# A change to a kernel

A Trainium2 kernel in raw Bass for eight cores. Each change is traced through the code before it is run; then its result is given, and at the end why.

## The inputs

From the reference program:

~~~python
D_MODEL = 1024
BATCH = 8
SEQ = 2048
DEPTH = 1
DEC_BATCH = 128
DEC_SEQ = 1
MIX_WIDTH = 2 * D_MODEL
CONV_CH = MIX_WIDTH // 2
CONV_GROUPS = 16
SHORT_CONV_W = 3
SSM_CH = MIX_WIDTH - CONV_CH
SSM_HEAD_DIM = 64
SSM_HEADS = SSM_CH // SSM_HEAD_DIM
SSM_GROUPS = 2
SSM_STATE = 128
SSM_CONV_W = 4
SSM_CHUNK = 128
XBC_CH = SSM_CH + 2 * SSM_GROUPS * SSM_STATE
IN_COLS = 3 * CONV_CH + SSM_CH + XBC_CH + SSM_HEADS
D_FF = 4 * D_MODEL
ALPHA = (2 * DEPTH) ** 0.25
BETA = (8 * DEPTH) ** -0.25
LN_EPS = 1e-5
RMS_EPS = 1e-5
def setup_inputs(seed: int = 0) -> dict:
    key = jax.random.key(seed)
    ks = jax.random.split(key, 32)
    f32 = jnp.float32
    nrm = lambda k, shape, s: jax.random.normal(k, shape, f32) * s
    dt0 = jnp.exp(jax.random.uniform(ks[20], (DEPTH, SSM_HEADS), f32, np.log(1e-3), np.log(1e-1)))
    return {
        'x_prompt': nrm(ks[0], (BATCH, SEQ, D_MODEL), 1.0),
        'x_sample': nrm(ks[1], (DEC_BATCH, DEC_SEQ, D_MODEL), 1.0),
        'state_conv': nrm(ks[2], (DEPTH, DEC_BATCH, SHORT_CONV_W - 1, CONV_CH), 1.0),
        'state_ssm_conv': nrm(ks[3], (DEPTH, DEC_BATCH, SSM_CONV_W - 1, XBC_CH), 1.0),
        'state_ssm': nrm(ks[4], (DEPTH, DEC_BATCH, SSM_HEADS, SSM_HEAD_DIM, SSM_STATE), 0.1),
        'c_prompt': nrm(ks[5], (BATCH, D_MODEL), 1.0),
        'c_sample': nrm(ks[6], (DEC_BATCH, D_MODEL), 1.0),
        'w_ada': nrm(ks[7], (DEPTH, D_MODEL, 6 * D_MODEL), 0.1 * D_MODEL ** -0.5),
        'b_ada': nrm(ks[8], (DEPTH, 6 * D_MODEL), 0.01),
        'w_in': nrm(ks[9], (DEPTH, D_MODEL, IN_COLS), D_MODEL ** -0.5),
        'conv_w': nrm(ks[10], (DEPTH, SHORT_CONV_W, CONV_CH), SHORT_CONV_W ** -0.5),
        'conv_norm_w': 1.0 + nrm(ks[11], (DEPTH, CONV_CH), 0.02),
        'ssm_conv_w': nrm(ks[12], (DEPTH, SSM_CONV_W, XBC_CH), SSM_CONV_W ** -0.5),
        'ssm_conv_b': nrm(ks[13], (DEPTH, XBC_CH), 0.01),
        'dt_bias': dt0 + jnp.log(-jnp.expm1(-dt0)),
        'a_log': jnp.log(jax.random.uniform(ks[14], (DEPTH, SSM_HEADS), f32, 1.0, 16.0)),
        'd_skip': 1.0 + nrm(ks[15], (DEPTH, SSM_HEADS), 0.02),
        'ssm_norm_w': 1.0 + nrm(ks[16], (DEPTH, SSM_CH), 0.02),
        'w_out': nrm(ks[17], (DEPTH, MIX_WIDTH, D_MODEL), BETA * MIX_WIDTH ** -0.5),
        'ln1_g': 1.0 + nrm(ks[18], (DEPTH, D_MODEL), 0.02),
        'ln1_b': nrm(ks[19], (DEPTH, D_MODEL), 0.01),
        'w_up': nrm(ks[21], (DEPTH, D_MODEL, D_FF), D_MODEL ** -0.5),
        'w_down': nrm(ks[22], (DEPTH, D_FF, D_MODEL), BETA * D_FF ** -0.5),
        'ln2_g': 1.0 + nrm(ks[23], (DEPTH, D_MODEL), 0.02),
        'ln2_b': nrm(ks[24], (DEPTH, D_MODEL), 0.01),
    }
~~~

## The kernel

This version passes the check below. Parts that the changes do not touch are left out, as marked.

~~~python
import numpy as np
from contextlib import ExitStack
import concourse.bass as bass
import concourse.mybir as mybir
from concourse.bass_utils import run_bass_kernel_spmd
F32 = mybir.dt.float32
BF16 = mybir.dt.bfloat16
AF = mybir.ActivationFunctionType
ALU = mybir.AluOpType
AX = mybir.AxisListType
T = 2048
NS = 16
NTOK = T + NS
ALPHA = 2.0 ** 0.25
LN_EPS = 1e-5 / (ALPHA * ALPHA)
RMS_EPS = 1e-5
# ... lines 17 to 19 left out
ORDER2 = [(2048, 16), (0, 512), (512, 512), (1024, 512), (1536, 256), (1792, 256)]
V_BADA, V_CW, V_CNW, V_SCW, V_SCB = 0, 48, 72, 80, 128
V_L1G, V_L1B, V_L2G, V_L2B = 140, 148, 156, 164
# ... lines 23 to 30 stand in the diff
def mm(pe, out, pairs):
    last = None
    for i, (l, m) in enumerate(pairs):
        last = pe.matmul(out, lhsT=l, rhs=m, start=(i == 0), stop=(i == len(pairs) - 1))
    return last
def heads(ap):
    return ap.rearrange("p (h x) -> p h x", x=64)
def build_program():
# ... lines 39 to 51 left out
    cst_d = din("consts", [128, NC_])
# ... lines 53 to 61 left out
    with ExitStack() as es:
        sem = lambda n: es.enter_context(nc.semaphore(n))
        sb = lambda n, sh, dt=F32: es.enter_context(nc.sbuf_tensor("s_" + n, sh, dt))
        R1 = sb("R1", [128, 16 * NTOK], BF16)
# ... lines 66 to 68 left out
        vecs = sb("vecs", [128, NV])
        cst = sb("cst", [128, NC_])
# ... lines 71 to 74 left out
        identb = sb("identb", [128, 128], BF16)
        bonesb = sb("bonesb", [128, 128], BF16)
        onesb = sb("onesb", [128, 128], BF16)
        DI = sb("DI", [128, 8, 128], BF16)
        maskb = sb("maskb", [128, 4, 128], BF16)
# ... lines 80 to 92 left out
        xcs = sb("xcs", [128, 12, NS])
        dts = sb("dts", [128, 8, NS])
        small = sb("small", [128, 64])
        psum = es.enter_context(nc.psum_tensor("pb", [128, 4096], F32))
        psumb = psum.bitcast(BF16)
        pb = [psum[:, i * 512:(i + 1) * 512] for i in range(8)]
        pbb = [psumb[:, i * 1024:(i + 1) * 1024] for i in range(8)]
        ymix = R1[:, :].rearrange("p (k t) -> p k t", t=NTOK)
        Uv = U[:, :].rearrange("p (k t) -> p k t", t=NTOK)
        R2b = R2.bitcast(BF16)
        R1f = R1.bitcast(F32)
        Ub32 = U.bitcast(F32)
        r2f = lambda off, n: R2[:, off:off + n]
# ... lines 106 to 112 stand in the diff
            blocks.append(wblk_d[d].rearrange("p (k c) -> p k c", c=256))
            return len(blocks) - 1
        D_ADA, D_XBC, D_Z, D_CONV, D_OUT, D_MLP = 0, 24, 30, 34, 46, 54
        B_ADA = [None] * 8
        B_XBC = [addblk(D_XBC)]
        for n in range(1, 7):
            if n < 6:
                B_XBC.append(addblk(D_XBC + n))
            for _ in range(3 if n < 6 else 1):
                B_ADA.append(addblk(D_ADA + len(B_ADA)))
        B_Z = [addblk(D_Z + c) for c in range(4)]
        B_CONV = [[addblk(D_CONV + 3 * kb + g) for g in range(3)] for kb in range(4)]
        B_OUT = {}
        for cb, h in ((1, 1), (2, 0), (2, 1), (3, 0), (3, 1)):
            B_OUT[cb, h] = addblk(D_OUT + 2 * cb + h)
# ... lines 128 to 131 left out
        SEQ = [(kx, h) for h in range(2) for kx in range(4)] + [(kx, h) for kx in range(4, 12) for h in range(2)]
        LATE = [1 if n >= 5 and n % 4 else 0 for n in range(21)] + [2, 2, 0]
        d_vecs, d_cst, d_cT, d_xs, d_stc, d_stsc, d_wdt = (sem("d_" + n) for n in ("vecs", "cst", "cT", "xs", "stc", "stsc", "wdt"))
        d_w = [sem(f"d_w{i}") for i in range(NSLOT)]
        d_xin = [sem(f"d_xin{i}") for i in range(4)]
        d_ada = [sem(f"d_ada{i}") for i in range(4)]
        d_st = [sem(f"d_st{i}") for i in range(2)]
        d_bc = [sem(f"d_bc{i}") for i in range(3)]
        d_nss = [sem(f"d_nss{i}") for i in range(2)]
        d_out = sem("d_out")
        d_wo = [sem(f"d_wo{i}") for i in range(3)]
        d_x = [sem(f"d_x{i}") for i in range(7)]
        c_act, c_dve = sem("c_act"), sem("c_dve")
        mm_ada, modv, u_act, u_dve, us_ok = sem("mm_ada"), sem("modv"), sem("u_act"), sem("u_dve"), sem("us_ok")
        mm_x, mm_xs, ac0, a_tail, tap, halo, silu, xsc, cs_ok, xcs_ok, l_ns, mm_dt, dts_ok = (
            sem(n) for n in ("mm_x", "mm_xs", "ac0", "a_tail", "tap", "halo", "silu", "xsc", "cs_ok", "xcs_ok", "l_ns", "mm_dt", "dts_ok"))
# ... lines 148 to 154 stand in the diff
        p_g, p_h, p_b, p_q, a_gcs, a_cB, a_sqc, a_rsc, v_pf, v_cA, v_gb, v_ymc, v_cz, l_ncp, l_ncs = (
            sem(n) for n in ("p_g", "p_h", "p_b", "p_q", "a_gcs", "a_cB", "a_sqc", "a_rsc", "v_pf", "v_cA", "v_gb", "v_ymc", "v_cz", "l_ncp", "l_ncs"))
        mm_o, v_xs, v_dns = (sem(n) for n in ("mm_o", "v_xs", "v_dns"))
        LN = [dict((n, sem(f"{n}{j}")) for n in ("v_x", "a_lsq", "p_mean", "p_msq", "v_stat", "a_rstd", "v_ln", "l_ln", "a_ln", "v_sv")) for j in range(2)]
        mm_up, a_rl, v_h, mm_dn, v_res = sem("mm_up"), sem("a_rl"), sem("v_h"), sem("mm_dn"), sem("v_res")
        xin = [x.rearrange("p (k t) -> p k t", t=512) for x in (R1f[:, 0:4096], R1f[:, 4096:8192], r2f(12320, 4096), R1f[:, 12352:16448])]
        ustmp = xcs[:, 0:8, :]
        ada0 = r2b(0, 16384).rearrange("p (b k c) -> p b k c", k=8, c=256)
        BCT = r2b(0, 4 * T).rearrange("p (k t) -> p k t", t=T)
        xps = [psum[:, i * 1024:(i + 1) * 1024] for i in range(3)]
        xac = [r2f(4096 + i * 1024, 1024) for i in range(3)]
        cs1, cs2 = (r2f(11300 + i * 192, 192).rearrange("p (k j) -> p k j", j=NS) for i in range(2))
        seam = lambda kx, d: small[:, 16 + (kx % 2) * 12 + d * 3:16 + (kx % 2) * 12 + d * 3 + d]
        E16 = r2f(10240, 1024)[0:16, :].rearrange("p (h x) -> p h x", x=64)
        dtr = r2f(11264, 16)[0:16, :]
        grp_of = lambda c: min((c - 16) // 6, 4)
        late_ada = lambda c: pb[7][:, 320 + (c - 16 - 6 * grp_of(c)) * 17:337 + (c - 16 - 6 * grp_of(c)) * 17]
        xdt = [R1[:, i * 1024:(i + 1) * 1024] for i in range(2)]
        xTb = R1[:, 2048:3072]
# ... lines 174 to 191 stand in the diff
        DIf = DI.bitcast(F32)[:].rearrange("p k c -> p (k c)")
        maskf = maskb.bitcast(F32)[:].rearrange("p k c -> p (k c)")
        T1s, BCtok = dtf[:, 0:1024], dtf[0:16, 0:512]
# ... lines 195 to 198 left out
        sqs = kj(maskb[:].rearrange("p k c -> p (k c)")[:, 256:384])
        BCb = [stsc[:].rearrange("p a b c -> p (a b c)")[:, 0:512], nscs_sb[:].rearrange("p a b c -> p (a b c)")[:, 0:512]]
        Stb = [r2f(11040 + i * 1024, 1024).rearrange("p (k n) -> p k n", n=128) for i in range(2)]
        pful = [r2f(i * 2052, 2050) for i in range(2)]
        gcs = [r2f(4104 + i * 512, 512) for i in range(2)]
        cA = [r2f(5128 + i * 512, 512) for i in range(3)]
        cB = [r2f(6664 + i * 512, 512) for i in range(2)]
        gbcv = [r2f(7688 + i * 512, 512) for i in range(3)]
        sqb = [r2b(9224 + i * 256, 512) for i in range(3)]
        rsq = [r2f(9992 + i * 512, 512) for i in range(2)]
        ps_s = r2f(11016, 16)
# ... lines 210 to 212 left out
        wo3 = [r2b(13312 + i * 1024, 2048).rearrange("p (k c) -> p k c", c=256) for i in range(3)]
# ... lines 214 to 237 left out
        for (cb, h), b in B_OUT.items():
# ... lines 239 to 258 left out
        def load_blocks(pool, b0, b1):
            for b in range(b0, b1):
                if b >= NSLOT:
                    pool.wait_ge(*used_up[b - NSLOT])
                pool.dma_start(out=wslot(b)[:, :, :], in_=blocks[b]).then_inc(d_w[b % NSLOT], 16)
        def pe_program(pe):
            def modulation(blk0, blk1):
                for c in range(2 * blk0, 2 * blk1):
# ... lines 267 to 269 left out
                    last = mm(pe, late_ada(c), [(col(b, kk, cc), cTb[:, kk, :]) for kk in range(8)])
# ... lines 271 to 273 left out
            for n in range(8):
                if n % 2 == 0:
                    pe.wait_ge(d_ada[n // 2], 16)
                for cc in range(2):
                    c = 2 * n + cc
                    last = mm(pe, pb[5][:, c * 32:c * 32 + 17], [(ada0[:, n, kk, cc * 128:(cc + 1) * 128], cTb[:, kk, :]) for kk in range(8)])
                last.then_inc(mm_ada, 1)
            late = 8
            for n, (kx, h) in enumerate(SEQ):
# ... lines 283 to 288 left out
                for i in (2 * h, 2 * h + 1):
                    if kx == 0:
                        pe.wait_ge(u_act, 4 * (i + 1))
                        pe.wait_ge(u_dve, 4 * (i + 1))
                    last = mm(pe, xps[n % 3][:, (i % 2) * 512:(i % 2 + 1) * 512], [(col(b, kk, cc), Uv[:, kk, i * 512:(i + 1) * 512]) for kk in range(8)])
                last.then_inc(mm_x, 1)
                if n >= 8 and n % 4 == 1 or n == 23:
                    pe.wait_ge(modv, 1 + n // 4 if n < 23 else 7)
                if h == 1:
                    if kx == 0:
                        pe.wait_ge(us_ok, 2)
                    mm(pe, pb[7][:, kx * 16:(kx + 1) * 16], [(col(b, kk, cc), Uv[:, kk, T:NTOK]) for kk in range(8)]).then_inc(mm_xs, 1)
                if n == 4:
                    pe.wait_ge(d_wdt, 16)
                    for c in range(16):
                        mm(pe, pb[6][:, c * 16:(c + 1) * 16], [(Uv[:, kk, c * 128:(c + 1) * 128], wdt[:, kk, :]) for kk in range(8)])
                    mm(pe, pb[6][0:16, 256:272], [(wdt[:, kk, :], Uv[:, kk, T:NTOK]) for kk in range(8)]).then_inc(p_dt, 1)
                if n == 12:
                    pe.wait_ge(ac_dve, 1)
                    pe.wait_ge(dts_ok, 1)
                    mm(pe, pb[6][:, 0:256], [(mle, dta)]).then_inc(p_cum, 1)
                    mm(pe, pb[6][:, 256:512], [(ones, dta)]).then_inc(p_cum, 1)
                if n == 13:
# ... lines 312 to 319 stand in the diff
                    for c in range(8):
                        last = pe.transpose(out=pbb[6][0:48, c * 128:(c + 1) * 128], in_=A3[:, q * 8 + c, :], identity=identb[:])
                    last.then_inc(p_a3, 1)
                if LATE[n]:
                    modulation(late, late + LATE[n])
                    late += LATE[n]
# ... lines 326 to 353 stand in the diff
                last.then_inc(p_z, 1)
            def state(m, g):
                pe.wait_ge(l_xw, m + 1)
                if m + g >= 1:
                    pe.wait_ge(v_sadd, 2 * m + g)
                mm(pe, pb[6][:, :], [(Btok[m % 2][:, g * 128:(g + 1) * 128], xdtw[m % 2][:, g * 512:(g + 1) * 512])]).then_inc(p_st, 1)
            def out_heads(m, g):
# ... lines 361 to 367 stand in the diff
                    pe.matmul(pb[4 + g][:, cs], lhsT=DI[:, kx, :], rhs=ymix[:, 8 + kx, m * 128:(m + 1) * 128], start=True, stop=False)
                    for h2 in range(2):
                        h = 2 * kx + h2
                        hs, ps = slice(h * 64, (h + 1) * 64), slice(h2 * 64, (h2 + 1) * 64)
                        pe.matmul(pb[4 + g][ps, cs], lhsT=xdt[m % 2][:, hs], rhs=Mh[m % 2][:, h, :], start=False, stop=False)
                        last = pe.matmul(pb[4 + g][ps, cs], lhsT=Sbf[:, hs], rhs=CE[m % 2][:, h, :], start=False, stop=True)
                last.then_inc(p_y, 1)
            for c in range(18):
                m = c - 1
                if c < 16:
# ... lines 378 to 383 stand in the diff
                    if c >= 1:
                        pe.wait_ge(v_m, 4 * c)
                    for g in range(2):
                        last = pe.transpose(out=pbb[1][:, 512 + g * 128:512 + (g + 1) * 128], in_=BCT[:, g, ts_], identity=identb[:])
                    last.then_inc(p_bT, 1)
                    if c == 0:
                        pe.wait_ge(modv, 7)
                        pe.wait_ge(dts_ok, 2)
                        pe.wait_ge(xsc, 1)
# ... lines 393 to 424 stand in the diff
                        last = mm(pe, pb[7][:, k * 16:(k + 1) * 16], [(col(B_Z[k // 2], kk, k % 2), Uv[:, kk, T:NTOK]) for kk in range(8)])
                    last.then_inc(p_zs, 1)
# ... lines 427 to 439 stand in the diff
            for s in range(NI + 2):
                if s < NI:
# ... lines 442 to 448 left out
                    mm(pe, pb[s % 2][:, 0:n], [(col(B_CONV[kb][0], kk, cc), Uv[:, kk, t0:t0 + n]) for kk in range(8)]).then_inc(p_g, 1)
                    if s >= 2:
                        pe.wait_ge(v_pf, s - 1)
                    mm(pe, pb[2 + s % 2][:, 0:n], [(col(B_CONV[kb][1], kk, cc), Uv[:, kk, t0:t0 + n]) for kk in range(8)]).then_inc(p_h, 1)
                if 0 <= s - 1 < NI:
# ... lines 454 to 459 left out
                    mm(pe, pb[4 + (s - 1) % 2][:, 0:n], [(col(B_CONV[kb][2], kk, cc), Uv[:, kk, t0:t0 + n]) for kk in range(8)]).then_inc(p_b, 1)
                if 0 <= s - 2 < NI:
# ... lines 462 to 465 left out
                    mm(pe, pb[6 + s % 2][:, 0:n], [(bonesb[:], sqb[(s - 2) % 3][:, 0:n])]).then_inc(p_q, 1)
# ... lines 467 to 476 left out
            for p, (t0, n) in enumerate(ORDER1):
                for kd in range(8):
                    cb, cc = divmod(kd, 2)
# ... lines 480 to 487 left out
                    if p == 0 and kd == 3:
                        pe.wait_ge(sm_act, 7)
                        for gr in range(2):
                            last = mm(pe, pb[7][:, gr * 16:(gr + 1) * 16], [(onesb[:], sqs[:, 4 * gr + kk, :]) for kk in range(4)])
# ... lines 492 to 530 left out
        def act_program(act):
            A = lambda out, in_, func=AF.Copy, **kw: act.activation(out=out, in_=in_, func=func, **kw)
# ... lines 533 to 546 left out
            def silu_of(n):
                kx, h = SEQ[n]
                act.wait_ge(tap, 3 * n + 3)
                if h == 1:
                    act.wait_ge(halo, 6 * kx + 6)
                out = ymix[:, 8 + kx, h * 1024:(h + 1) * 1024] if kx < 8 else BCT[:, kx - 8, h * 1024:(h + 1) * 1024]
                A(out, xac[n % 3], AF.Silu, bias=vecs[:, V_SCB + kx:V_SCB + kx + 1]).then_inc(silu, 1)
            for n, (kx, h) in enumerate(SEQ):
# ... lines 555 to 557 left out
                A(xac[n % 3], xps[n % 3], AF.Copy, scale=vecs[:, V_SCW + 36 + kx:V_SCW + 37 + kx]).then_inc(ac0, 1)
                if h == 0 and kx >= 4:
                    act.wait_ge(halo, 6 * (kx - 3))
                A(small[:, (kx % 4) * 4:(kx % 4) * 4 + 3] if h == 0 else nscp_sb[:, kx, :], xps[n % 3][:, 1021:1024]).then_inc(a_tail, 1)
                if n >= 1:
                    silu_of(n - 1)
                if n == 8:
# ... lines 565 to 567 left out
                    A(spt[1], spt[1], AF.Exp, scale=-1.0).then_inc(sp_act, 1)
                    act.wait_ge(sp_act, 2)
                    A(spt[1], spt[1], AF.Ln, bias=1.0).then_inc(sp_act, 1)
                if n == 14:
                    act.wait_ge(p_cum, 2)
                    A(acs, pb[6][:, 0:256]).then_inc(ac_act, 1)
                    A(dec, pb[6][:, 256:512], AF.Exp).then_inc(ac_act, 1)
# ... lines 575 to 584 stand in the diff
            act.wait_ge(mm_dt, 1)
            A(dts[:].rearrange("p a b -> p (a b)"), pb[7][:, 192:320]).then_inc(dts_ok, 1)
            silu_of(23)
            act.wait_ge(cs_ok, 8)
            A(xcs[:], cs1, AF.Silu).then_inc(xcs_ok, 1)
            def exp_rows(c, q):
                Q = 4 * c + q
                act.wait_ge(p_row, Q + 1)
                if Q >= 2:
                    act.wait_ge(l_ce, Q - 1)
                A(Eq[q % 2], pb[2][:, :].rearrange("p (h s) -> p h s", s=128), AF.Exp).then_inc(a_E, 1)
            def exp_segs(c, q):
                Q = 4 * c + q
                act.wait_ge(p_seg, Q + 1)
                if Q >= 2:
                    act.wait_ge(v_m, Q - 1)
                A(Lq[q % 2], pb[3][:, :].rearrange("p (h s) -> p h s", s=128), AF.Exp).then_inc(a_L, 1)
            def half_tanh(k):
                act.wait_ge(p_z, k + 1)
# ... lines 604 to 613 stand in the diff
                    act.wait_ge(p_ss, m // 2)
# ... lines 615 to 660 stand in the diff
            A(t2s, t2s, AF.Exp, scale=-1.0).then_inc(sm_act, 1)
            act.wait_ge(sm_act, 2)
            A(t2s, t2s, AF.Ln, bias=1.0).then_inc(sm_act, 1)
# ... lines 664 to 670 stand in the diff
                if j >= 1:
                    act.wait_ge(v_st, 3 * j)
                for k in range(8):
                    last = A(T1s[:, k * 128:(k + 1) * 128], BCb[j % 2][:, (k // 4) * 128:(k // 4 + 1) * 128], AF.Copy, scale=xdts[:, k, j:j + 1])
                last.then_inc(a_bx, 1)
            act.wait_ge(v_cz, 2)
            for s in range(NI + 2):
# ... lines 678 to 685 left out
                if 0 <= s - 2 < NI:
# ... lines 687 to 690 left out
                    A(rsq[m % 2][:, 0:n2], pb[6 + m % 2][:, 0:n2], AF.Ln, scale=1.0 / 64, bias=RMS_EPS).then_inc(a_rsc, 1)
                    act.wait_ge(a_rsc, 2 * m + 1)
                    A(rsq[m % 2][:, 0:n2], rsq[m % 2][:, 0:n2], AF.Exp, scale=-0.5).then_inc(a_rsc, 1)
                if s < NI and i < 4:
# ... lines 695 to 697 left out
                    A(cB[s % 2], pful[k % 2][:, t0:t0 + n], AF.Identity, scale=vecs[:, V_CW + k:V_CW + k + 1]).then_inc(a_cB, 1)
# ... lines 699 to 753 left out
            def ln2_out(p, kk):
                t0, n = ORDER2[p]
                act.wait_ge(LN[1]["l_ln"], 8 * p + kk + 1)
                A(X1(kk, t0, n), lt1[(8 * p + kk) % 4][:, 0:n], AF.Identity, scale=vecs[:, V_L2G + kk:V_L2G + kk + 1],
                  bias=vecs[:, V_L2B + kk:V_L2B + kk + 1]).then_inc(LN[1]["a_ln"], 1)
# ... lines 759 to 768 left out
        def dve_program(dve):
            def tt(out, in0, in1, op):
                return dve.tensor_tensor(out=out, in0=in0, in1=in1, op=op)
            def ts(out, in0, s1, s2=None, op0=ALU.mult, op1=None):
                if op1 is None:
                    return dve.tensor_scalar(out=out, in0=in0, scalar1=s1, scalar2=None, op0=op0)
                return dve.tensor_scalar(out=out, in0=in0, scalar1=s1, scalar2=s2, op0=op0, op1=op1)
            def stt(out, in0, s, in1, op0=ALU.mult, op1=ALU.add):
                return dve.scalar_tensor_tensor(out=out, in0=in0, scalar=s, in1=in1, op0=op0, op1=op1)
            dve.wait_ge(d_cst, 16)
            dve.wait_ge(d_vecs, 16)
# ... lines 780 to 791 stand in the diff
                c0, c1 = (0, 16, 22, 28, 34, 40, 48)[grp:grp + 2]
                src = (pb[7][:, 320:320 + (c1 - c0) * 17].rearrange("p (c x) -> p c x", x=17) if grp
                       else pb[5][:, :].rearrange("p (c x) -> p c x", x=32)[:, :, 0:17])
                tt(mod[:, c0:c1, :], src, bc(vecs[:, V_BADA + c0:V_BADA + c1].unsqueeze(2), [128, c1 - c0, 17]), ALU.add).then_inc(modv, 1)
            mod_bias(0)
            dve.wait_ge(modv, 1)
            ts(mod[:, 8:16, :], mod[:, 8:16, :], 1.0, op0=ALU.add).then_inc(modv, 1)
            dve.wait_ge(modv, 2)
            for i in range(4):
                dve.wait_ge(d_xin[i], 16)
                for kk in range(1, 8, 2):
                    ts(Uv[:, kk, i * 512:(i + 1) * 512], xin[i][:, kk, :], mod[:, 8 + kk, 0:1], mod[:, kk, 0:1], ALU.mult, ALU.add).then_inc(u_dve, 1)
# ... lines 804 to 808 left out
            wb = lambda k: bc(vecs[:, V_SCW + k * 12:V_SCW + k * 12 + 12].unsqueeze(2), [128, 12, NS])
# ... lines 810 to 818 left out
            tt(cs1, cs1, bc(vecs[:, V_SCB:V_SCB + 12].unsqueeze(2), [128, 12, NS]), ALU.add).then_inc(cs_ok, 1)
            d3 = lambda ap: ap.rearrange("p (c h) -> p c h", h=16)
            for n, (kx, h) in enumerate(SEQ):
                w = lambda k: vecs[:, V_SCW + k * 12 + kx:V_SCW + k * 12 + kx + 1]
# ... lines 823 to 826 left out
                for d in (1, 2, 3):
                    if d > 1:
                        dve.wait_ge(tap, 3 * n + d - 1)
                    stt(ac[:, d:1024], ps[:, 0:1024 - d], w(3 - d), ac[:, d:1024]).then_inc(tap, 1)
                if n == 6:
                    dve.wait_ge(p_dt, 1)
                    tt(d3(spt[0]), d3(pb[6][:, 0:256]), bc(vecs[:, V_DTB:V_DTB + 16].unsqueeze(1), [128, 16, 16]), ALU.add).then_inc(sp_dve, 1)
                    dve.tensor_copy(out=dtr, in_=pb[6][0:16, 256:272]).then_inc(dts_ok, 1)
                if n == 9:
                    dve.wait_ge(sp_act, 3)
                    ts(spt[0], spt[0], 0.0, op0=ALU.max).then_inc(sp_dve, 1)
# ... lines 838 to 844 stand in the diff
                    tt(wst, acs, pb[6][:, 256:512], ALU.subtract).then_inc(ac_dve, 1)
                    r1, r2 = d3(spt[0]), d3(spt[1])
# ... lines 847 to 861 left out
            tt(cs1, cs1, cs2, ALU.add).then_inc(cs_ok, 1)
            dve.wait_ge(ac_dve, 3)
# ... lines 864 to 884 stand in the diff
                half = Sst[:, g * 512:(g + 1) * 512]
                tt(half, pb[6][:, :], half, ALU.add).then_inc(v_sadd, 1)
            def gate(m, g):
                dve.wait_ge(p_y, 2 * m + g + 1)
# ... lines 889 to 916 stand in the diff
            ts(mod[:, 40:48, :], mod[:, 40:48, :], 1.0, 1.0 / ALPHA, op0=ALU.add, op1=ALU.mult).then_inc(modv, 1)
            dve.wait_ge(modv, 10)
# ... lines 919 to 924 left out
            dve.wait_ge(v_fin, 64)
            dve.wait_ge(p_y, 32)
            dve.wait_ge(p_seg, 64)
            dve.wait_ge(l_xw, 16)
            tt(t13, dts[:], bc(vecs[:, V_DTBCH:V_DTBCH + 8].unsqueeze(2), [128, 8, NS]), ALU.add).then_inc(sm_dve, 1)
            dve.wait_ge(sm_act, 3)
            ts(t1s, t1s, 0.0, op0=ALU.max).then_inc(sm_dve, 1)
# ... lines 932 to 934 left out
            tt(dAch, dtch, bc(anegch[:, :].unsqueeze(2), [128, 8, NS]), ALU.mult).then_inc(sm_dve, 1)
            tt(xdts, xcs[:, 0:8, :], dtch, ALU.mult).then_inc(sm_dve, 1)
            def sample_state(j):
# ... lines 938 to 942 left out
                tt(T1s.rearrange("p (g k n) -> p g k n", g=2, k=4), Sj.rearrange("p (g k n) -> p g k n", g=2, k=4), bc(C.unsqueeze(2), [128, 2, 4, 128]), ALU.mult).then_inc(v_st, 1)
# ... lines 944 to 1075 left out
            for q in range(4):
# ... lines 1077 to 1088 left out
                for j, (kd, t0, n) in enumerate(dn_order(q)):
# ... lines 1090 to 1092 left out
                    if n > NS:
                        stt(X, bank_dn(q, j)[:, 0:n], mod[:, 40 + kd, 0:1], X).then_inc(v_res, 1)
# ... lines 1095 to 1114 left out
            ln_shift(LN[1], 5, ORDER2)
            dve.wait_ge(LN[1]["v_stat"], 24)
            for kk in range(8):
# ... lines 1118 to 1130 stand in the diff
            pool.wait_ge(u_act, 12)
# ... lines 1132 to 1137 stand in the diff
                    ac, tail = xac[n % 3], small[:, (kx % 4) * 4:(kx % 4) * 4 + 3]
                    pool.wait_ge(a_tail, n + 1)
                    for d in (1, 2, 3):
                        if kx >= 2:
                            pool.wait_ge(halo, 6 * (kx - 1))
                        pool.tensor_scalar(out=seam(kx, d), in0=tail[:, 3 - d:3], scalar1=vecs[:, V_SCW + (3 - d) * 12 + kx:V_SCW + (3 - d) * 12 + kx + 1],
                                           scalar2=None, op0=ALU.mult).then_inc(halo, 1)
                    pool.wait_ge(tap, 3 * n + 3)
                    for d in (1, 2, 3):
                        pool.wait_ge(halo, 6 * kx + 2 + d)
                        pool.tensor_tensor(out=ac[:, 0:d], in0=seam(kx, d), in1=ac[:, 0:d], op=ALU.add).then_inc(halo, 1)
                if n in (4, 6, 10, 14, 18, 22):
                    load_blocks(pool, nxt, nxt + (1 if n == 4 else 4))
# ... lines 1151 to 1163 stand in the diff
                    if c >= 2:
                        pool.wait_ge(p_st, 2 * (c - 1))
                    pool.tensor_tensor(out=heads(xdtw[c % 2]), in0=heads(xTb), in1=bc(wst[:, c * 16:(c + 1) * 16].unsqueeze(2), [128, 16, 64]), op=ALU.mult).then_inc(l_xw, 1)
                    for q in range(4):
                        pool.wait_ge(a_E, 4 * c + q + 1)
                        if c >= 2:
# ... lines 1170 to 1179 stand in the diff
            for kb in range(4):
                for cc in range(2):
                    k = kb * 2 + cc
                    for j in (2 * k, 2 * k + 1):
                        pool.wait_ge(d_st[j % 2], 16 * (j // 2 + 1))
                        pool.tensor_tensor(out=Stb[j % 2], in0=Stb[j % 2], in1=bc(dAch[:, :, j].unsqueeze(2), [128, 8, 128]), op=ALU.mult).then_inc(l_sd, 1)
# ... lines 1186 to 1191 left out
                load_blocks(pool, b + 5, b + 8)
# ... lines 1193 to 1278 left out
def kernel(x_prompt, x_sample, state_conv, state_ssm_conv, state_ssm, c_prompt, c_sample,
# ... lines 1280 to 1288 left out
    vecs = np.zeros((128, NV), np.float32)
# ... lines 1290 to 1303 left out
    vecs[:, V_SNWCH:V_SNWCH + 8] = _fm(ssm_norm_w, 8)
    vecs[:, V_ALB:V_ALB + 16] = a_log[None, :]
    vecs[:, V_DTB:V_DTB + 16] = dt_bias[None, :]
    vecs[:, V_DSB:V_DSB + 16] = d_skip[None, :]
    consts = np.zeros((128, NC_), np.float32)
# ... lines 1309 to 1315 stand in the diff
    in_b, out_b = _blocks(w_in[:, 0:5632]), [_blocks(w_out[h * 1024:(h + 1) * 1024]) for h in range(2)]
    up_b, dn_b = _blocks(w_up), [_blocks(w_down[q * 1024:(q + 1) * 1024]) for q in range(4)]
    seq = [_blocks(w_ada), in_b[16:22], in_b[12:16]]
    seq += [in_b[g * 4 + kb][None] for kb in range(4) for g in (1, 2, 0)]
    seq += [out_b[h][cb][None] for cb in range(4) for h in range(2)]
# ... lines 1321 to 1356 left out
~~~

## The check

Each version is built for the chip and then run in the instruction-level simulator with its race detector on. The run must end, and the outputs must be finite and agree with the reference within bounds. A version can fail by a data race, a semaphore race, a deadlock, NaN or inf, wrong values, a read of memory that it has not written, or a refusal by the build. The simulator fills memory that was never written with NaN and refuses most reads of bytes that still belong to an earlier tile.

## Change 1, to the kernel above

~~~diff
--- before.py
+++ after.py
@@ -23,8 +23,8 @@
 V_DCH, V_ALCH, V_DTBCH, V_SNWCH = 172, 180, 188, 196
 V_ALB, V_DTB, V_DSB = 204, 220, 236
 NV = 252
-C_ID, C_MLE, C_MGT, C_BONES, C_ONES, C_SEL = 0, 128, 256, 384, 512, 640
-NC_ = 656
+C_ID, C_MLE, C_PAIR, C_BONES, C_ONES, C_SEL, C_BEHIND = 0, 128, 256, 384, 512, 640, 656
+NC_ = 784
 MASKED = -1e30
 def bc(ap, shape):
     return ap.broadcast_to(shape)
@@ -106,7 +106,6 @@
         r2b = lambda off, n: R2b[:, 2 * off:2 * off + n]
         ident = cst[:, C_ID:C_ID + 128]
         mle = cst[:, C_MLE:C_MLE + 128]
-        mgt = cst[:, C_MGT:C_MGT + 128]
         ones = cst[:, C_ONES:C_ONES + 128]
         blocks = []
         def addblk(d):
@@ -148,7 +147,7 @@
         p_dt, sp_dve, sp_act, p_cum, ac_act, ac_dve, v_a3, p_a3, a_a3 = (
             sem(n) for n in ("p_dt", "sp_dve", "sp_act", "p_cum", "ac_act", "ac_dve", "v_a3", "p_a3", "a_a3"))
         p_xT, p_bT, p_cb, p_row, p_seg, p_y, p_st, p_z, p_ss = (sem(n) for n in ("p_xT", "p_bT", "p_cb", "p_row", "p_seg", "p_y", "p_st", "p_z", "p_ss"))
-        a_xt, a_btok, a_E, a_L, a_sbf, a_th, a_sq, a_rs = (sem(n) for n in ("a_xt", "a_btok", "a_E", "a_L", "a_sbf", "a_th", "a_sq", "a_rs"))
+        v_cb, a_xt, a_btok, a_E, a_L, l_sbf, a_th, a_sq, a_rs = (sem(n) for n in ("v_cb", "a_xt", "a_btok", "a_E", "a_L", "l_sbf", "a_th", "a_sq", "a_rs"))
         v_xd, v_m, v_sadd, v_z, v_gate, v_fin, v_s0 = (sem(n) for n in ("v_xd", "v_m", "v_sadd", "v_z", "v_gate", "v_fin", "v_s0"))
         l_xw, l_ce, l_dec = sem("l_xw"), sem("l_ce"), sem("l_dec")
         sm_dve, sm_act, p_sT, a_bx, l_sd, v_st, p_zs, zs_ok, p_sn = (sem(n) for n in ("sm_dve", "sm_act", "p_sT", "a_bx", "l_sd", "v_st", "p_zs", "zs_ok", "p_sn"))
@@ -174,18 +173,17 @@
         xdtw = [R1[:, 3072 + i * 1024:4096 + i * 1024] for i in range(2)]
         Btok = [R1[:, 5120 + i * 256:5376 + i * 256] for i in range(2)]
         A3 = R1[:, 5632:6400].rearrange("p (c x) -> p c x", x=48)
-        acs3 = R1[0:48, 6400:8448]
+        acs3 = R1[:, 6400:8448]
         sqp = R1[:, 8448:10496].rearrange("p (k t) -> p k t", t=256)
         Lq = [R1f[:, 5248 + i * 512:5760 + i * 512].rearrange("p (h s) -> p h s", s=128) for i in range(2)]
         Eq = [R1f[:, 6272 + i * 512:6784 + i * 512].rearrange("p (h s) -> p h s", s=128) for i in range(2)]
         th = R1f[:, 7296:7808].rearrange("p (k t) -> p k t", t=256)
         zs = [r2f(4096 + i * 2048, 2048).rearrange("p (k t) -> p k t", t=256) for i in range(2)]
         sel = r2b(8192, 2048)[0:48, :].rearrange("p (h s) -> p h s", s=128)
-        nsel = r2b(9216, 2048)[0:48, :].rearrange("p (h s) -> p h s", s=128)
+        nsel = r2b(9216, 2048).rearrange("p (h s) -> p h s", s=128)
         Mh = [r2b(10240 + i * 1024, 2048).rearrange("p (h s) -> p h s", s=128) for i in range(2)]
         CE = [r2b(12288 + i * 1024, 2048).rearrange("p (h s) -> p h s", s=128) for i in range(2)]
         Sst, Sbf = r2f(14336, 1024), r2b(15360, 1024)
-        rstdp = r2f(15872, 512).rearrange("p (g t) -> p g t", t=256)
         dtall, dta, acs, dec, wst = (dtb[:, i, :] for i in range(5))
         spt = [r2f(7168 + i * 256, 256) for i in range(2)]
         dtf = dtb[:].rearrange("p a b -> p (a b)")
@@ -312,8 +310,8 @@
                     for k in range(8):
                         last = pe.matmul(pb[7][:, 192 + k * 16:208 + k * 16], lhsT=E16[:, 2 * k:2 * k + 2, :], rhs=dtr, start=True, stop=True)
                     last.then_inc(mm_dt, 1)
-                if n in (19, 21):
-                    q = (n - 19) // 2
+                if n in (18, 21):
+                    q = (n - 18) // 3
                     pe.wait_ge(v_a3, 5)
                     if q == 1:
                         pe.wait_ge(a_a3, 1)
@@ -326,28 +324,25 @@
             pe.wait_ge(ac_dve, 3)
             pe.wait_ge(silu, 23)
             pe.wait_ge(a_tail, 23)
-            pe.wait_ge(v_s0, 4)
+            pe.wait_ge(v_s0, 9)
             def rows(c, q):
                 if 4 * c + q >= 1:
                     pe.wait_ge(a_E, 4 * c + q)
                 for j in range(4):
-                    last = pe.matmul(pb[2][:, j * 128:(j + 1) * 128], lhsT=sel[:, 4 * q + j, :], rhs=acs3[:, c * 128:(c + 1) * 128], start=True, stop=True)
+                    last = pe.matmul(pb[2][:, j * 128:(j + 1) * 128], lhsT=sel[:, 4 * q + j, :], rhs=acs3[0:48, c * 128:(c + 1) * 128], start=True, stop=True)
                 last.then_inc(p_row, 1)
             def segs(c, q):
                 if 4 * c + q >= 1:
                     pe.wait_ge(a_L, 4 * c + q)
-                pe.matmul(pb[3][:, :], lhsT=identb[:], rhs=maskb[:], start=True, stop=False)
-                pe.matmul(pb[3][:, :], lhsT=acs3[:, c * 128:(c + 1) * 128], rhs=nsel[:, 4 * q:4 * q + 4, :], start=False, stop=False)
+                pe.matmul(pb[3][:, :], lhsT=acs3[:, c * 128:(c + 1) * 128], rhs=nsel[:, 4 * q:4 * q + 4, :], start=True, stop=False)
                 for j in range(4):
-                    last = pe.matmul(pb[3][:, j * 128:(j + 1) * 128], lhsT=sel[:, 4 * q + j, :], rhs=acs3[:, c * 128:(c + 1) * 128], start=False, stop=(j == 3))
+                    last = pe.matmul(pb[3][:, j * 128:(j + 1) * 128], lhsT=sel[:, 4 * q + j, :], rhs=acs3[0:48, c * 128:(c + 1) * 128], start=False, stop=(j == 3))
                 last.then_inc(p_seg, 1)
             def gate_proj(c, u):
                 k = 2 * c + u
                 ku = (c % 2) * 2 + u
                 if k >= 1:
                     pe.wait_ge(v_z, k)
-                if u == 1 and c >= 3 and c % 2 == 1:
-                    pe.wait_ge(a_rs, c - 2)
                 pe.wait_ge(*loaded(B_Z[ku]))
                 for cc in range(2):
                     last = mm(pe, pb[7][:, cc * 256:(cc + 1) * 256], [(col(B_Z[ku], kk, cc), Uv[:, kk, (c // 2) * 256:(c // 2 + 1) * 256]) for kk in range(8)])
@@ -361,7 +356,7 @@
                 pe.wait_ge(v_m, 4 * m + 2 * g + 2)
                 pe.wait_ge(l_ce, 4 * m + 2 * g + 2)
                 if m >= 1:
-                    pe.wait_ge(a_sbf, 2 * (m - 1) + g + 1)
+                    pe.wait_ge(l_sbf, 2 * (m - 1) + g + 1)
                     pe.wait_ge(v_gate, 2 * (m - 1) + g + 1)
                 for kx in range(4 * g, 4 * g + 4):
                     cs = slice((kx % 4) * 128, (kx % 4 + 1) * 128)
@@ -378,6 +373,8 @@
                     ts_ = slice(c * 128, (c + 1) * 128)
                     if c >= 1:
                         pe.wait_ge(v_xd, c)
+                    if c >= 4 and c % 2 == 0:
+                        pe.wait_ge(v_fin, 4 * (c - 2))
                     for kx in range(8):
                         last = pe.transpose(out=pbb[0][:, kx * 128:(kx + 1) * 128], in_=ymix[:, 8 + kx, ts_], identity=identb[:])
                     last.then_inc(p_xT, 1)
@@ -393,32 +390,31 @@
                         pe.wait_ge(a_a3, 2)
                     if c == 7:
                         pe.wait_ge(silu, 24)
-                    gate_proj(c, 0)
+                    rows(c, 0)
+                    segs(c, 0)
                     pe.wait_ge(a_btok, c + 1)
                     for g in range(2):
                         last = pe.matmul(pb[1][:, g * 128:(g + 1) * 128], lhsT=BCT[:, g, ts_], rhs=BCT[:, 2 + g, ts_], start=True, stop=True)
                     last.then_inc(p_cb, 1)
-                    rows(c, 0)
-                    segs(c, 0)
+                    rows(c, 1)
+                    segs(c, 1)
+                    gate_proj(c, 0)
                 if 1 <= c <= 16:
                     state(m, 0)
-                if c < 16:
-                    rows(c, 1)
-                    segs(c, 1)
-                if 1 <= c <= 16:
                     out_heads(m, 0)
-                if c >= 3 and c % 2 == 1:
-                    pe.wait_ge(v_z, min(2 * c + 1, 32))
-                    pe.wait_ge(a_sq, 2 * (c - 1))
-                    if c == 17:
-                        pe.wait_ge(zs_ok, 1)
-                    for g in range(2):
-                        last = mm(pe, pb[7][:, g * 256:(g + 1) * 256], [(onesb[:], sqp[:, 4 * g + kk, :]) for kk in range(4)])
-                    last.then_inc(p_ss, 1)
                 if c < 16:
                     rows(c, 2)
                     segs(c, 2)
+                if c >= 3 and c % 2 == 1:
+                    pe.wait_ge(v_xd, min(c + 1, 16))
+                    pe.wait_ge(a_sq, 2 * (c - 1))
+                    for g in range(2):
+                        last = mm(pe, pb[0][:, g * 256:(g + 1) * 256], [(onesb[:], sqp[:, 4 * g + kk, :]) for kk in range(4)])
+                    last.then_inc(p_ss, 1)
+                if c < 16:
                     gate_proj(c, 1)
+                    rows(c, 3)
+                    segs(c, 3)
                 if c == 16:
                     pe.wait_ge(v_z, 32)
                     for k in range(8):
@@ -427,13 +423,10 @@
                 if 1 <= c <= 16:
                     state(m, 1)
                     out_heads(m, 1)
-                if c < 16:
-                    rows(c, 3)
-                    segs(c, 3)
             pe.wait_ge(xcs_ok, 1)
-            pe.wait_ge(v_xd, 16)
+            pe.wait_ge(a_L, 64)
             for k in range(4):
-                last = pe.transpose(out=pb[0][0:16, k * 128:(k + 1) * 128], in_=xcs[:, 8 + k, :], identity=ident)
+                last = pe.transpose(out=pb[3][0:16, k * 128:(k + 1) * 128], in_=xcs[:, 8 + k, :], identity=ident)
             last.then_inc(p_sT, 1)
             pe.wait_ge(sm_act, 5)
             pe.wait_ge(v_fin, 64)
@@ -575,10 +568,11 @@
                 if n == 17:
                     act.wait_ge(ac_dve, 2)
                     A(wst, wst, AF.Exp, scale=-1.0).then_inc(ac_act, 1)
-                if n in (21, 23):
-                    q = (n - 21) // 2
+                if n in (19, 22):
+                    q = (n - 19) // 3
                     act.wait_ge(p_a3, q + 1)
-                    A(acs3[:, q * 1024:(q + 1) * 1024], pbb[6][0:48, 0:1024]).then_inc(a_a3, 1)
+                    act.wait_ge(v_s0, 9)
+                    A(acs3[0:48, q * 1024:(q + 1) * 1024], pbb[6][0:48, 0:1024]).then_inc(a_a3, 1)
             act.wait_ge(mm_xs, 12)
             act.wait_ge(modv, 7)
             A(nscs_sb[:, :, :, 2], pb[7][:, 0:192].rearrange("p (k j) -> p k j", j=NS)).then_inc(xsc, 1)
@@ -604,10 +598,6 @@
                 if k >= 1:
                     act.wait_ge(v_z, k)
                 A(th, pb[7][:, :].rearrange("p (k t) -> p k t", t=256), AF.Tanh, scale=0.5).then_inc(a_th, 1)
-            def cast_state(m, g):
-                act.wait_ge(v_sadd, 2 * m + g + 1)
-                act.wait_ge(p_y, 2 * m + g + 1)
-                A(Sbf[:, g * 512:(g + 1) * 512], Sst[:, g * 512:(g + 1) * 512]).then_inc(a_sbf, 1)
             def square(m, g):
                 act.wait_ge(v_gate, 2 * m + g + 1)
                 if m >= 2 and m % 2 == 0:
@@ -615,46 +605,41 @@
                 ts_ = slice((m % 2) * 128, (m % 2 + 1) * 128)
                 A(sqp[:, 4 * g:4 * g + 4, ts_], zs[(m // 2) % 2][:, 4 * g:4 * g + 4, ts_], AF.Square).then_inc(a_sq, 1)
             for c in range(18):
-                m = c - 1
                 if c < 16:
                     act.wait_ge(p_xT, c + 1)
                     if c >= 1:
                         act.wait_ge(l_xw, c)
                     A(xTb, pbb[0][:, 0:1024]).then_inc(a_xt, 1)
+                    exp_rows(c, 0)
+                    exp_segs(c, 0)
                     act.wait_ge(p_bT, c + 1)
                     if c >= 2:
                         act.wait_ge(p_st, 2 * (c - 1))
                     A(Btok[c % 2], pbb[1][:, 512:768]).then_inc(a_btok, 1)
                 if c >= 2:
                     square(c - 2, 0)
+                if c < 16:
+                    exp_rows(c, 1)
+                    exp_segs(c, 1)
+                if c >= 2:
                     square(c - 2, 1)
                 if c < 16:
                     half_tanh(2 * c)
-                    exp_rows(c, 0)
-                    exp_segs(c, 0)
-                    exp_rows(c, 1)
-                    exp_segs(c, 1)
-                if 1 <= c <= 16:
-                    cast_state(m, 0)
+                    exp_rows(c, 2)
+                    exp_segs(c, 2)
                 if c == 16:
                     act.wait_ge(p_zs, 1)
                     A(zsS[:].rearrange("p k j -> p (k j)"), pb[7][:, 0:128]).then_inc(zs_ok, 1)
                 if c >= 3 and c % 2 == 1:
                     P = (c - 3) // 2
                     act.wait_ge(p_ss, P + 1)
-                    if P >= 1:
-                        act.wait_ge(v_fin, 8 * P)
-                    A(rstdp, pb[7][:, :].rearrange("p (g t) -> p g t", t=256), AF.Ln, scale=1.0 / 512, bias=4 * RMS_EPS).then_inc(a_rs, 1)
+                    A(pb[0][:, :], pb[0][:, :], AF.Ln, scale=1.0 / 512, bias=4 * RMS_EPS).then_inc(a_rs, 1)
                     act.wait_ge(a_rs, 2 * P + 1)
-                    A(rstdp, rstdp, AF.Exp, scale=-0.5).then_inc(a_rs, 1)
+                    A(pb[0][:, :], pb[0][:, :], AF.Exp, scale=-0.5).then_inc(a_rs, 1)
                 if c < 16:
-                    exp_rows(c, 2)
-                    exp_segs(c, 2)
-                    half_tanh(2 * c + 1)
                     exp_rows(c, 3)
                     exp_segs(c, 3)
-                if 1 <= c <= 16:
-                    cast_state(m, 1)
+                    half_tanh(2 * c + 1)
             act.wait_ge(sm_dve, 1)
             A(t2s, t1s, AF.Abs).then_inc(sm_act, 1)
             act.wait_ge(sm_act, 1)
@@ -664,7 +649,7 @@
             act.wait_ge(sm_dve, 4)
             A(dAch, dAch, AF.Exp).then_inc(sm_act, 1)
             act.wait_ge(p_sT, 1)
-            A(BCtok, pb[0][0:16, :]).then_inc(sm_act, 1)
+            A(BCtok, pb[3][0:16, :]).then_inc(sm_act, 1)
             def sample_bx(j):
                 act.wait_ge(d_bc[1 + j % 2], 16 * (j // 2 + 1))
                 act.wait_ge(sm_dve, 5)
@@ -780,12 +765,14 @@
             for kx in range(8):
                 last = ts(DI[:, kx, :], ident, vecs[:, V_DCH + kx:V_DCH + kx + 1])
             last.then_inc(c_dve, 1)
-            ts(maskb[:], bc(cst[:, C_MGT:C_MGT + 128].unsqueeze(1), [128, 4, 128]), MASKED).then_inc(c_dve, 1)
             dve.wait_ge(c_act, 6)
             ts(aneg[:], aneg[:], -1.0).then_inc(c_dve, 1)
             ts(anegch[:], anegch[:], -1.0).then_inc(c_dve, 1)
+            dve.memset(nsel[32:64], 0.0).then_inc(v_s0, 1)
+            ts(nsel[64:128], bc(cst[64:128, C_BEHIND:C_BEHIND + 128].unsqueeze(1), [64, 16, 128]), MASKED).then_inc(v_s0, 1)
+            dve.wait_ge(v_s0, 2)
             for out, sign in ((sel, 1.0), (nsel, -1.0)):
-                ts(out, bc(cst[0:48, C_SEL:C_SEL + 16].unsqueeze(2), [48, 16, 128]), sign).then_inc(v_s0, 1)
+                ts(out[0:48], bc(cst[0:48, C_SEL:C_SEL + 16].unsqueeze(2), [48, 16, 128]), sign).then_inc(v_s0, 1)
             ts(E16, bc(cst[0:16, C_ID:C_ID + 16].unsqueeze(2), [16, 16, 64]), 1.0).then_inc(c_dve, 1)
             def mod_bias(grp):
                 dve.wait_ge(mm_ada, (8, 11, 14, 17, 20, 24)[grp])
@@ -838,7 +825,7 @@
                     dve.wait_ge(sp_dve, 2)
                     tt(dtall, spt[0], spt[1], ALU.add).then_inc(sp_dve, 1)
                     dve.wait_ge(sp_dve, 3)
-                    dve.wait_ge(c_dve, 5)
+                    dve.wait_ge(c_dve, 4)
                     tt(d3(dta), d3(dtall), bc(aneg[:, :].unsqueeze(1), [128, 16, 16]), ALU.mult).then_inc(ac_dve, 1)
                 if n == 15:
                     dve.wait_ge(ac_act, 2)
@@ -864,21 +851,25 @@
             def finish(P, kx0):
                 dve.wait_ge(a_rs, 2 * P + 2)
                 for kx in range(kx0, kx0 + 4):
-                    stt(ymix[:, 8 + kx, P * 256:(P + 1) * 256], zs[P % 2][:, kx, :], vecs[:, V_SNWCH + kx:V_SNWCH + kx + 1], rstdp[:, kx // 4, :],
+                    stt(ymix[:, 8 + kx, P * 256:(P + 1) * 256], zs[P % 2][:, kx, :], vecs[:, V_SNWCH + kx:V_SNWCH + kx + 1], pb[0][:, (kx // 4) * 256:(kx // 4 + 1) * 256],
                         ALU.mult, ALU.mult).then_inc(v_fin, 1)
             def gate_silu(c, u):
                 k = 2 * c + u
                 ku = (c % 2) * 2 + u
                 dve.wait_ge(a_th, k + 1)
                 if c >= 4:
-                    dve.wait_ge(v_fin, 8 * ((c - 4) // 2) + 4 * (c % 2) + 4)
+                    dve.wait_ge(v_fin, 8 * ((c - 4) // 2) + 8)
                 stt(zs[(c // 2) % 2][:, 2 * ku:2 * ku + 2, :], th, 1.0, pb[7][:, :].rearrange("p (k t) -> p k t", t=256), ALU.add, ALU.mult).then_inc(v_z, 1)
+            def mask_scores(c):
+                dve.wait_ge(p_cb, c + 1)
+                cb = pb[1][:, 0:256].rearrange("p (g t) -> p g t", t=128)
+                tt(cb, cb, bc(mle.unsqueeze(1), [128, 2, 128]), ALU.mult).then_inc(v_cb, 1)
             def weigh(c, q):
                 dve.wait_ge(a_L, 4 * c + q + 1)
-                dve.wait_ge(p_cb, c + 1)
+                dve.wait_ge(v_cb, c + 1)
                 if c >= 2:
                     dve.wait_ge(p_y, 2 * (c - 2) + q // 2 + 1)
-                tt(Mh[c % 2][:, 4 * q:4 * q + 4, :], Lq[q % 2], bc(pb[1][:, (q // 2) * 128:(q // 2 + 1) * 128].unsqueeze(1), [128, 4, 128]), ALU.mult).then_inc(v_m, 1)
+                stt(Mh[c % 2][:, 4 * q:4 * q + 4, :], Lq[q % 2], 1.0, bc(pb[1][:, (q // 2) * 128:(q // 2 + 1) * 128].unsqueeze(1), [128, 4, 128]), ALU.min, ALU.mult).then_inc(v_m, 1)
             def add_state(m, g):
                 dve.wait_ge(p_st, 2 * m + g + 1)
                 dve.wait_ge(l_dec, m + 1)
@@ -889,28 +880,32 @@
                 dve.wait_ge(v_z, 4 * (m // 2) + 2 * g + 2)
                 Z = zs[(m // 2) % 2][:, 4 * g:4 * g + 4, (m % 2) * 128:(m % 2 + 1) * 128]
                 tt(Z, pb[4 + g][:, :].rearrange("p (k s) -> p k s", s=128), Z, ALU.mult).then_inc(v_gate, 1)
-            for c in range(20):
+            for c in range(18):
                 m = c - 1
-                if c >= 4:
-                    finish((c - 4) // 2, 4 * (c % 2))
                 if c < 16:
                     dve.wait_ge(a_xt, c + 1)
                     if c >= 2:
                         dve.wait_ge(p_y, 2 * (c - 1))
                     tt(heads(xdt[c % 2]), heads(pbb[0][:, 0:1024]), bc(dtall[:, c * 16:(c + 1) * 16].unsqueeze(2), [128, 16, 64]), ALU.mult).then_inc(v_xd, 1)
-                    gate_silu(c, 0)
+                    mask_scores(c)
                     weigh(c, 0)
                     weigh(c, 1)
+                    gate_silu(c, 0)
                 if 1 <= c <= 16:
                     add_state(m, 0)
                     gate(m, 0)
                 if c < 16:
-                    gate_silu(c, 1)
                     weigh(c, 2)
                     weigh(c, 3)
+                if c >= 3 and c % 2 == 1:
+                    finish((c - 3) // 2, 0)
+                if c < 16:
+                    gate_silu(c, 1)
                 if 1 <= c <= 16:
                     add_state(m, 1)
                     gate(m, 1)
+                if c >= 3 and c % 2 == 1:
+                    finish((c - 3) // 2, 4)
             dve.wait_ge(modv, 7)
             ts(mod[:, 32:40, :], mod[:, 32:40, :], 1.0, op0=ALU.add).then_inc(modv, 1)
             ts(mod[:, 16:24, :], mod[:, 16:24, :], 1.0, 1.0 / ALPHA, op0=ALU.add, op1=ALU.mult).then_inc(modv, 1)
@@ -1118,13 +1113,13 @@
                 ln_scale(LN[1], 5, kk, ORDER2, freed2)
         def pool_program(pool):
             for i in range(4):
+                if i == 3:
+                    load_blocks(pool, B_XBC[0], B_XBC[0] + 1)
                 pool.dma_start(out=r2b(2048 * i, 4096), in_=wada_d[i]).then_inc(d_ada[i], 16)
             pool.dma_start(out=wdt[:], in_=wdt_d.rearrange("p (k c) -> p k c", c=16)).then_inc(d_wdt, 16)
-            pool.wait_ge(mm_ada, 8)
-            load_blocks(pool, B_XBC[0], B_XBC[0] + 1)
-            pool.wait_ge(d_xin[1], 16)
+            pool.wait_ge(d_xin[0], 16)
             load_blocks(pool, B_XBC[1], B_XBC[1] + 1)
-            pool.wait_ge(d_xin[3], 16)
+            pool.wait_ge(d_xin[2], 16)
             load_blocks(pool, B_XBC[1] + 1, B_XBC[2])
             pool.wait_ge(d_stsc, 16)
             pool.tensor_copy(out=nscs_sb[:, :, :, 0:2], in_=stsc[:, :, :, 1:3]).then_inc(l_ns, 1)
@@ -1132,6 +1127,12 @@
             pool.wait_ge(u_dve, 12)
             pool.memset(Sst, 0.0).then_inc(v_s0, 1)
             pool.memset(Sbf, 0.0).then_inc(v_s0, 1)
+            pool.wait_ge(v_s0, 6)
+            pool.memset(acs3[32:64, :], 0.0).then_inc(v_s0, 1)
+            for i in range(2):
+                pool.wait_ge(v_s0, 7 + i)
+                pool.tensor_copy(out=acs3[64:128, i * 1024:(i + 1) * 1024].rearrange("p (c s) -> p c s", s=128), in_=bc(cst[64:128, C_PAIR:C_PAIR + 128].unsqueeze(1), [64, 8, 128])).then_inc(v_s0, 1)
+            pool.wait_ge(v_s0, 9)
             nxt = B_XBC[2]
             for n, (kx, h) in enumerate(SEQ):
                 if h == 1:
@@ -1151,13 +1152,17 @@
                     nxt += 1 if n == 4 else 4
             assert nxt == B_Z[3] + 1
             nxt = B_Z[3] + 1
-            pool.wait_ge(v_s0, 4)
+            def cast_state(m, g):
+                pool.wait_ge(v_sadd, 2 * m + g + 1)
+                pool.wait_ge(p_y, 2 * m + g + 1)
+                pool.tensor_copy(out=Sbf[:, g * 512:(g + 1) * 512], in_=Sst[:, g * 512:(g + 1) * 512]).then_inc(l_sbf, 1)
+            pool.wait_ge(v_s0, 9)
             pool.wait_ge(ac_dve, 3)
             for c in range(17):
                 m = c - 1
                 if c >= 1:
                     if m >= 1:
-                        pool.wait_ge(a_sbf, 2 * m)
+                        pool.wait_ge(l_sbf, 2 * m)
                     pool.tensor_tensor(out=heads(Sst), in0=heads(Sst), in1=bc(dec[:, m * 16:(m + 1) * 16].unsqueeze(2), [128, 16, 64]), op=ALU.mult).then_inc(l_dec, 1)
                 if c < 16:
                     pool.wait_ge(a_xt, c + 1)
@@ -1170,10 +1175,13 @@
                             pool.wait_ge(p_y, 2 * (c - 2) + q // 2 + 1)
                         pool.tensor_tensor(out=CE[c % 2][:, 4 * q:4 * q + 4, :], in0=Eq[q % 2],
                                            in1=bc(BCT[:, 2 + q // 2, c * 128:(c + 1) * 128].unsqueeze(1), [128, 4, 128]), op=ALU.mult).then_inc(l_ce, 1)
+                        if 1 <= c < 16 and q >= 2:
+                            cast_state(m, q - 2)
             load_blocks(pool, nxt, B_CONV[0][2] + 1)
             load_blocks(pool, B_CONV[0][2] + 1, B_CONV[1][1] + 1)
             pool.wait_ge(v_fin, 64)
             pool.wait_ge(d_out, 48)
+            pool.wait_ge(l_sbf, 30)
             for i in range(3):
                 pool.dma_start(out=wo3[i], in_=wblk_d[D_OUT + i].rearrange("p (k c) -> p k c", c=256)).then_inc(d_wo[i], 16)
             pool.wait_ge(sm_act, 4)
@@ -1309,7 +1317,8 @@
     idx = np.arange(128)
     consts[:, C_ID:C_ID + 128] = np.eye(128, dtype=np.float32)
     consts[:, C_MLE:C_MLE + 128] = (idx[:, None] <= idx[None, :])
-    consts[:, C_MGT:C_MGT + 128] = (idx[:, None] > idx[None, :])
+    consts[64:, C_PAIR:C_PAIR + 128] = (idx[:64, None] == idx[None, :] // 2)
+    consts[64:, C_BEHIND:C_BEHIND + 128] = (idx[:64, None] > idx[None, :] // 2)
     consts[:, C_BONES:C_BONES + 128] = ((idx[:, None] // 64) == (idx[None, :] // 64))
     consts[:, C_ONES:C_ONES + 128] = 1.0
     consts[0:48, C_SEL:C_SEL + 16] = np.tile(np.eye(16, dtype=np.float32), (3, 1))
~~~

### Trace

1. Hunks in order:
- Constants: `C_MGT` becomes `C_PAIR`; `C_BEHIND` at 656; `NC_` = 784. `cst` grows 512 bytes per partition. `mgt` goes.
- Semaphores: `a_sbf` becomes `l_sbf`; `v_cb` is added.
- `acs3` and `nsel` widen from 48 to 128 partitions; `rstdp` goes.
- PE: A3 transposes at n = 18, 21; `v_s0` 9; the mask joins the `nsel` matmul; the `p_ss` sums move from bank 7 to bank 0; `p_sT` moves to bank 3; the loop is reordered.
- ACT: `acs3` copies at n = 19, 22; state cast removed; Ln/Exp run in place in bank 0; reordered.
- DVE: mask fill dropped, `nsel` rows filled, `c_dve` 5 to 4, `mask_scores`, `min` in `weigh`, `finish` moved.
- Pool: earlier weight loads, `acs3` fills, state casts, wait `l_sbf` 30.
- Host: PAIR and BEHIND tables.

2. `v_s0`. DVE adds 1 (`nsel[32:64]`) and 2 (`nsel[64:128]`), waits 2, then writes `sel` and `nsel[0:48]` (3, 4). Pool adds 5, 6 with `Sst`, `Sbf`, waits 6, then 7, 8, 9. Could Pool's first two meet the DVE wait for 2? Pool first waits `u_dve` 12, which DVE raises after that wait in its own program. No. The overlap of rows 32..47 in `nsel` is ordered by the wait. The overlap in `acs3` is ordered by ACT's `act.wait_ge(v_s0, 9)`.

3. Who fills the wide operands? `nsel`: rows 0..47, 32..63, 64..127, all 16 heads. `acs3`: 32..63 zero; 64..127 by two copies of 1024 columns, covering 2048; 0..47 by ACT in two halves. PE waits `a_a3` 2 at c = 0 before `rows`. Pool's read of `cst` follows `d_cst` through `v_s0` 6. Start partitions 32 and 64 step partitions by dim 0.
Aliases: `acs3` is R1 bf16 6400..8448, over `xin[0]` and `xin[1]`; Pool's `u_act` 12 and `u_dve` 12 cover tiles 0 to 2. `nsel` is R2 9216..10240; `ada0` ends at 8192, `E16` starts at 10240. Omitted declarations cannot be checked for aliases.

4. Is the mask right? Column s of `acs3` has PAIR row s//2 set, so the sum adds -1e30 where s//2 > t//2. Left unmasked above the diagonal are s = t+1 with t even. There Exp may exceed 1: dt times A with dt_bias at most softplus inverse of 0.1, about -2.25, and a roughly unit-variance projection; a 4.7 sigma draw gives dt near 2.6, times 16 about 41, and exp(41) is finite. `ALU.min` with 1.0 bounds it, and `mask_scores` zeroes s > t through `mle`. For s <= t the true factor is at most 1, so `min` is harmless. Zero times -1e30 is zero.

5. Bank 1. `bT` waits `v_m` 4c; ACT reads, `a_btok`; PE writes the scores after `a_btok` c+1; DVE masks after `p_cb`, then `weigh` waits `v_cb`. The DVE operations have one PSUM input each and an fp32 PSUM output, as the Trainium skill's PSUM page requires. No two engines hold the bank together.

6. Bank 3. The first `segs` matmul has `start=True` over 512 columns, then four K = 48 matmuls accumulate by column. One group is open, so no bits are cleared under another.

7. Bank 0. c = 3: xT is read by ACT (`a_xt`), then DVE (`v_xd`); PE waits `v_xd` 4 and `a_sq` 4, writes the sums; ACT takes Ln, waits, then Exp in place; `finish(0, ...)` waits `a_rs` 2. At c = 4 xT waits `v_fin` 8, c = 6 waits 16, c = 16 waits 56. At c = 17 the wait is `v_xd` 16. c = 5 has no pending sums before xT. In-place reuse of bank 0 is closed.

8. Cycle search at c = 3. PE: rows/segs 0, cb, rows/segs 1, gate_proj 0, state(2,0), out_heads(2,0), rows/segs 2, sums, gate_proj 1, rows/segs 3, state(2,1), out_heads(2,1). ACT: exp 0 needs `l_ce` 11 and `v_m` 11, both from c = 2. Btok then releases cb. Its squares need `v_gate` 4, from c = 2. half_tanh(6) follows `p_z` 7. Ln follows the sums, which need only `a_sq` 4 and exp 1. Exp 3 needs segs 3 after gate_proj(3,1), which waits `v_z` 7 from `gate_silu(3,0)`, ahead of weigh 2 on DVE. `finish` comes after weigh 3, then `gate_silu(3,1)`, whose half_tanh(7) follows exp 3. `finish(0,4)` follows gate(2,1). No cycle.
For c = 4 `gate_silu` waits 8, c = 5 waits 8, c = 6 waits 16: all reached at the previous odd c. `gate(0,1)` waits `v_z` 4, met by `gate_silu(1,1)` just before it.

9. Pool casts. At c, `cast_state(c-1, 0)` follows CE 2 and needs `v_sadd` 2m+1 and `p_y` 2m+1; add_state(m,0) needs `l_dec`, raised at the start of the same Pool trip. CE 3 needs rows 3, which needs no cast of this trip. The second cast needs `p_y` 2m+2, whose `l_sbf` wait is for m-1. Casts total 30 (m = 0..14); out_heads(15) asks 29 and 30, and Pool at c = 16 asks 30. The cast is SBUF to SBUF, legal for GpSimd, and the self-wait on `l_sbf` precedes the next decay.

10. Start and end counts. `c_dve` was DI, mask, aneg, anegch, E16 = 5; now 4, matching the wait. A hidden wait on 5 would hang; none is printed. `p_sT` waits `a_L` 64, so ACT has left bank 3; `BCtok` overwrites `dtall`, whose readers are done by the `v_xd` 16 wait PE passed at c = 17. `sm_act` 5 is BCtok, before PE goes on. Dropping the c = 17 `zs_ok` wait leaves bank 7 guarded by `v_fin` 64, whose `a_rs` 16 lies after that copy on ACT.

11. A3. PE at n = 18 waits `v_a3` 5. The increments are left out, somewhere after DVE's n = 15 start. At n ≤ 18 DVE can run, since mm_x 19 is posted; n = 19 or later would hang. The printed line `r1, r2 = ...` starts the split inside n = 15, which suggests it is early. Bank 6 is last read at `ac_dve` 2, ahead of it on DVE. At n = 21 PE waits `a_a3` 1 from ACT n = 19, whose inputs are all posted.

12. Early loads. Block 0 now loads before `mm_ada` 8, and the `d_xin` waits are shorter. If `wslot` aliased the staging areas this would race; its lines are omitted. The printed `ada0` and `xin` lie in R1 and R2. The later Pool memsets still follow `u_dve` 12.

13. Weighing: no fault follows from the printed lines. The riskiest access is the bank 0 statistics kept in PSUM for `finish`; `pe.wait_ge(v_fin, 4 * (c - 2))` closes it. What remains is unseen: the place of `v_a3`, hidden `c_dve` waits and the slots' address. The forecast is a pass.

Verdict before the run: it passes the check (chance of passing: 80 in 100).

### Result

The version passed the check. It also gave the right result on a Trainium2 chip.

## Why change 1 passed

A near version failed with a data race:

~~~text
RaceCondition: Serialization hazard (Pool instruction with Q7 core 2 writing SBUF partitions 32-47 then Pool instruction with Q7 core 0 writing SBUF partitions 32-47): the earlier instruction is Pool instruction #17 and engine Pool is only synchronized with Pool instructions through #4 when the current instruction issues; two Q7 cores both reading, or both writing, the same 16 SBUF partitions at the same time can corrupt data and hang the Pool engine (seen on trn2 hardware). Make the Pool engine wait for the earlier instruction's completion before it issues the current one.
Earlier instruction:
[cut]
~~~

From that version to this one:

~~~diff
--- before.py
+++ after.py
@@ -1128,7 +1128,10 @@
             pool.memset(Sst, 0.0).then_inc(v_s0, 1)
             pool.memset(Sbf, 0.0).then_inc(v_s0, 1)
+            pool.wait_ge(v_s0, 6)
             pool.memset(acs3[32:64, :], 0.0).then_inc(v_s0, 1)
             for i in range(2):
+                pool.wait_ge(v_s0, 7 + i)
                 pool.tensor_copy(out=acs3[64:128, i * 1024:(i + 1) * 1024].rearrange("p (c s) -> p c s", s=128), in_=bc(cst[64:128, C_PAIR:C_PAIR + 128].unsqueeze(1), [64, 8, 128])).then_inc(v_s0, 1)
+            pool.wait_ge(v_s0, 9)
             nxt = B_XBC[2]
             for n, (kx, h) in enumerate(SEQ):
@@ -1173,13 +1176,11 @@
                         pool.tensor_tensor(out=CE[c % 2][:, 4 * q:4 * q + 4, :], in0=Eq[q % 2],
                                            in1=bc(BCT[:, 2 + q // 2, c * 128:(c + 1) * 128].unsqueeze(1), [128, 4, 128]), op=ALU.mult).then_inc(l_ce, 1)
-                        if c >= 1 and q >= 2:
+                        if 1 <= c < 16 and q >= 2:
                             cast_state(m, q - 2)
-                if c == 16:
-                    cast_state(m, 0)
-                    cast_state(m, 1)
             load_blocks(pool, nxt, B_CONV[0][2] + 1)
             load_blocks(pool, B_CONV[0][2] + 1, B_CONV[1][1] + 1)
             pool.wait_ge(v_fin, 64)
             pool.wait_ge(d_out, 48)
+            pool.wait_ge(l_sbf, 30)
             for i in range(3):
                 pool.dma_start(out=wo3[i], in_=wblk_d[D_OUT + i].rearrange("p (k c) -> p k c", c=256)).then_inc(d_wo[i], 16)
~~~

The easiest place to break is Pool's fill of `acs3`. `pool.memset(Sst, 0.0)` and `pool.memset(Sbf, 0.0)` start at partition 0, so core 2 writes partitions 32-47. `pool.memset(acs3[32:64, :], 0.0)` starts at 32, so core 0 writes those same partitions. Program order does not separate them: the Trainium skill's GPSIMD page says that consecutive Pool instructions are no barrier between Q7 cores. The rule against two cores both writing (or both reading) the same 16 partitions comes from the message.

`pool.wait_ge(v_s0, 6)` keeps it right. DVE's four increments and the two memsets make six, and no other increment can precede it. The near version lacked that line, and its message names exactly core 2, then core 0, writing 32-47. The earlier instruction, #17, is likely one of those two memsets.

The copies into `acs3[64:128]` start at 64, so core 0 serves 64-79, which core 4 serves in a start-0 instruction. `pool.wait_ge(v_s0, 9)` finishes them before the loop's later Pool work. `pool.wait_ge(v_s0, 7 + i)` also orders the memset and the copies; whether those waits are needed alone was not run.

The trace in hindsight. The forecast was right, but the trace never weighed this hazard. Step 2 recorded that Pool "waits 6" and treated it as semaphore counting. Step 3 closed the new start partitions with dim 0 alone, and step 13 called the bank 0 statistics riskiest.

Step 7 is false at "c = 16 waits 56": that wait stands under `if c < 16`, so the last is c = 14, waiting 48. The c = 17 sums are instead held by `a_sq` 32, which needs `v_gate` 32, after `finish(6, 4)` on DVE.

Step 8 is false at "need only `a_sq` 4 and exp 1": `v_xd` 4 is also awaited, and `out_heads(2,0)` comes before.

Step 5 is false where it gives both DVE operations "an fp32 PSUM output": only `mask_scores` writes PSUM, while `weigh` writes `Mh`, a bf16 view of `R2`.

Steps 10 to 12 rested partly on left-out lines; the pass finds no failure there.

To carry over. When a change adds a Pool instruction whose operand starts at a partition other than 0, count the Q7 cores from that start and check that a semaphore wait or an explicit drain separates it from other Pool instructions, earlier or later, in which another core serves the same 16 partitions in the same direction (both writing, or both reading).
